# Splitting the adaLN scale-and-shift of the transposed activations between the Vector and Scalar engines

A Trainium2 kernel in raw Bass, reviewed for correctness before it was run.

## The reference

~~~python
import math
import jax, jax.numpy as jnp
from jax import lax
import numpy as np
D_MODEL = 1024
BATCH = 1
SEQ = 1024
DEPTH = 2
GLA_HEADS = 4
GLA_DV = D_MODEL // 8
GLA_DK = GLA_DV // 2
GLA_LOWRANK = 16
GLA_TAU = 16.0
GLA_CHUNK = 64
DIFF_HEADS = 4
DIFF_DV = D_MODEL // 8
DIFF_DQK = DIFF_DV // 2
Q_BLOCK = 128
REL_BUCKETS = 32
REL_MAX_DIST = 128
MIX_WIDTH = GLA_HEADS * GLA_DV + DIFF_HEADS * DIFF_DV
D_FF = -(-8 * D_MODEL // (3 * 256)) * 256
RMS_EPS = 1e-6
IN_SIZES = [
    GLA_HEADS * GLA_DK,
    GLA_HEADS * GLA_DK,
    GLA_HEADS * GLA_DV,
    GLA_HEADS * GLA_DV,
    GLA_LOWRANK,
    DIFF_HEADS * 2 * DIFF_DQK,
    DIFF_HEADS * 2 * DIFF_DQK,
    DIFF_HEADS * DIFF_DV,
]
IN_WIDTH = sum(IN_SIZES)
IN_SPLITS = [int(s) for s in np.cumsum(IN_SIZES)[:-1]]
kernel_name = "hymba_gla_diffattn_t5bias_sandwich_adaln"
def rms_norm(x, g):
    xf = x.astype(jnp.float32)
    y = xf * lax.rsqrt(jnp.mean(xf * xf, axis=-1, keepdims=True) + RMS_EPS)
    return (y * g.astype(jnp.float32)).astype(x.dtype)
def t5_bucket(rel):
    max_exact = REL_BUCKETS // 2
    n = jnp.maximum(rel, 0)
    nf = jnp.maximum(n, 1).astype(jnp.float32)
    large = max_exact + (jnp.log(nf / max_exact) / math.log(REL_MAX_DIST / max_exact)
                         * (REL_BUCKETS - max_exact)).astype(jnp.int32)
    large = jnp.minimum(large, REL_BUCKETS - 1)
    return jnp.where(n < max_exact, n, large)
def gla_chunked(q, k, v, log_a):
    B, S, H, dk = q.shape
    dv = v.shape[-1]
    C = GLA_CHUNK
    N = S // C
    def blk(t):
        return t.astype(jnp.float32).reshape(B, N, C, H, t.shape[-1]).transpose(0, 3, 1, 2, 4)
    q, k, v, log_a = blk(q) * (dk ** -0.5), blk(k), blk(v), blk(log_a)
    b = jnp.cumsum(log_a, axis=3)
    b_last = b[:, :, :, -1:, :]
    q_e = q * jnp.exp(b)
    k_e = k * jnp.exp(-b)
    causal = jnp.tril(jnp.ones((C, C), dtype=bool))
    a_intra = jnp.where(causal, jnp.einsum('bhncd,bhnjd->bhncj', q_e, k_e), 0.0)
    o_intra = jnp.einsum('bhncj,bhnjv->bhncv', a_intra, v)
    u = jnp.einsum('bhncd,bhncv->bhndv', k * jnp.exp(b_last - b), v)
    decay = jnp.exp(b_last[:, :, :, 0, :])
    def step(state, inp):
        u_n, d_n = inp
        return d_n[..., None] * state + u_n, state
    _, s_prev = lax.scan(step, jnp.zeros((B, H, dk, dv), jnp.float32),
                         (jnp.moveaxis(u, 2, 0), jnp.moveaxis(decay, 2, 0)))
    s_prev = jnp.moveaxis(s_prev, 0, 2)
    o = o_intra + jnp.einsum('bhncd,bhndv->bhncv', q_e, s_prev)
    return o.transpose(0, 2, 3, 1, 4).reshape(B, S, H, dv)
def diff_attention(q, k, v, rel_bias, lam):
    S = q.shape[1]
    scale = DIFF_DQK ** -0.5
    bias_tab = rel_bias.astype(jnp.float32)
    outs = []
    for i in range(S // Q_BLOCK):
        q0 = i * Q_BLOCK
        end = q0 + Q_BLOCK
        s = jnp.einsum('bqhmd,bkhmd->bhmqk', q[:, q0:end], k[:, :end]).astype(jnp.float32) * scale
        rel = jnp.arange(q0, end)[:, None] - jnp.arange(end)[None, :]
        bias = jnp.transpose(bias_tab[t5_bucket(rel)], (2, 0, 1))
        s = s + bias[None, :, None]
        s = jnp.where(rel >= 0, s, -jnp.inf)
        p = jax.nn.softmax(s, axis=-1)
        a = p[:, :, 0] - lam * p[:, :, 1]
        outs.append(jnp.einsum('bhqk,bkhv->bqhv', a.astype(v.dtype), v[:, :end]))
    return jnp.concatenate(outs, axis=1)
def token_mixer(h, w_in, w_gla_gate, b_gla_gate, gla_norm, diff_lambda, diff_norm,
                rel_bias, w_out, lam_init):
    B, S, _ = h.shape
    proj = h @ w_in
    gq, gk, gv, gr, ga, dq, dk, dv = jnp.split(proj, IN_SPLITS, axis=-1)
    log_a = jax.nn.log_sigmoid((ga @ w_gla_gate + b_gla_gate).astype(jnp.float32)) / GLA_TAU
    o_g = gla_chunked(gq.reshape(B, S, GLA_HEADS, GLA_DK), gk.reshape(B, S, GLA_HEADS, GLA_DK),
                      gv.reshape(B, S, GLA_HEADS, GLA_DV), log_a.reshape(B, S, GLA_HEADS, GLA_DK))
    o_g = rms_norm(o_g, gla_norm) * jax.nn.silu(gr.reshape(B, S, GLA_HEADS, GLA_DV).astype(jnp.float32))
    lf = diff_lambda.astype(jnp.float32)
    lam = jnp.exp(jnp.sum(lf[0] * lf[1])) - jnp.exp(jnp.sum(lf[2] * lf[3])) + lam_init
    o_d = diff_attention(dq.reshape(B, S, DIFF_HEADS, 2, DIFF_DQK), dk.reshape(B, S, DIFF_HEADS, 2, DIFF_DQK),
                         dv.reshape(B, S, DIFF_HEADS, DIFF_DV), rel_bias, lam)
    o_d = rms_norm(o_d.astype(jnp.float32), diff_norm) * (1.0 - lam_init)
    o = jnp.concatenate([o_g.reshape(B, S, -1), o_d.reshape(B, S, -1)], axis=-1).astype(h.dtype)
    return o @ w_out
def swiglu(h, w_gate_up, w_down):
    gate, up = jnp.split(h @ w_gate_up, 2, axis=-1)
    return (jax.nn.silu(gate) * up) @ w_down
def setup_inputs(seed: int = 0) -> dict:
    key = jax.random.key(seed)
    ks = jax.random.split(key, 16)
    f32 = jnp.float32
    nrm = lambda k, shape, s: jax.random.normal(k, shape, f32) * s
    return {
        "x": nrm(ks[0], (BATCH, SEQ, D_MODEL), 1.0),
        "c": nrm(ks[1], (BATCH, D_MODEL), 1.0),
        "w_mod": nrm(ks[2], (DEPTH, D_MODEL, 6 * D_MODEL), 0.5 * D_MODEL ** -0.5),
        "b_mod": nrm(ks[3], (DEPTH, 6 * D_MODEL), 0.02),
        "norm_gains": 1.0 + nrm(ks[4], (DEPTH, 4, D_MODEL), 0.05),
        "w_in": nrm(ks[5], (DEPTH, D_MODEL, IN_WIDTH), D_MODEL ** -0.5),
        "w_gla_gate": nrm(ks[6], (DEPTH, GLA_LOWRANK, GLA_HEADS * GLA_DK), GLA_LOWRANK ** -0.5),
        "b_gla_gate": nrm(ks[7], (DEPTH, GLA_HEADS * GLA_DK), 0.1),
        "gla_norm": 1.0 + nrm(ks[8], (DEPTH, GLA_DV), 0.05),
        "diff_lambda": nrm(ks[9], (DEPTH, 4, DIFF_DQK), 0.1),
        "diff_norm": 1.0 + nrm(ks[10], (DEPTH, DIFF_DV), 0.05),
        "rel_bias": nrm(ks[11], (REL_BUCKETS, DIFF_HEADS), 0.5),
        "w_out": nrm(ks[12], (DEPTH, MIX_WIDTH, D_MODEL), MIX_WIDTH ** -0.5),
        "w_gate_up": nrm(ks[13], (DEPTH, D_MODEL, 2 * D_FF), D_MODEL ** -0.5),
        "w_down": nrm(ks[14], (DEPTH, D_FF, D_MODEL), D_FF ** -0.5),
    }
def reference(x, c, w_mod, b_mod, norm_gains, w_in, w_gla_gate, b_gla_gate, gla_norm,
              diff_lambda, diff_norm, rel_bias, w_out, w_gate_up, w_down):
    cond = jax.nn.silu(c)
    for l in range(DEPTH):
        lam_init = 0.8 - 0.6 * math.exp(-0.3 * l)
        mod = (cond @ w_mod[l] + b_mod[l])[:, None, :]
        sh1, sc1, g1, sh2, sc2, g2 = jnp.split(mod, 6, axis=-1)
        h = rms_norm(x, norm_gains[l, 0]) * (1.0 + sc1) + sh1
        y = token_mixer(h, w_in[l], w_gla_gate[l], b_gla_gate[l], gla_norm[l], diff_lambda[l],
                        diff_norm[l], rel_bias, w_out[l], lam_init)
        x = x + g1 * rms_norm(y, norm_gains[l, 1])
        h = rms_norm(x, norm_gains[l, 2]) * (1.0 + sc2) + sh2
        y = swiglu(h, w_gate_up[l], w_down[l])
        x = x + g2 * rms_norm(y, norm_gains[l, 3])
    return x
_drawn_inputs = setup_inputs
def setup_inputs(seed=0):
    import zlib
    import numpy as np
    out = dict(_drawn_inputs(seed))
    spreads = {}
    factors = {'b_gla_gate': 3.736, 'gla_norm': 4.142, 'diff_lambda': 4.811, 'diff_norm': 3.144}
    for name, (base, spread) in spreads.items():
        noise = np.random.default_rng([zlib.crc32(name.encode()), seed]).standard_normal(out[name].shape)
        drawn = base * np.exp(spread * noise) if base else spread * noise
        out[name] = __import__('jax').numpy.asarray(drawn.astype(out[name].dtype))
    for name, factor in factors.items():
        out[name] = (out[name] * factor).astype(out[name].dtype)
    return out
~~~

## The kernel before

This version passed the check below.

Parts that the change does not touch are left out, as marked.

~~~python
import math
import numpy as np
import concourse.bass as bass
from concourse import mybir
from contextlib import ExitStack
F32 = mybir.dt.float32
F32R = mybir.dt.float32r
ACT = mybir.ActivationFunctionType
ALU = mybir.AluOpType
AX = mybir.AxisListType
D = 1024
S = 1024
L = 2
P = 128
KT = D // P
NT = S // P
HALF = 512
LOW = 16
DK = 64
DV = 128
CH = 64
HEADS = 4
FF = -(-8 * D // (3 * 256)) * 256
JT = FF // P
W_IN = 3088
C_GQ, C_GK, C_GV, C_GR, C_GA, C_DQ, C_DV = 0, 256, 512, 1024, 1536, 1552, 2576
EPS = 1e-6
BUCKETS, MAX_DIST = 32, 128
MASKED = -3.0e38
NEAR = 2 * P
N_GA, N_GK0, N_WG, N_GK1, N_GQ0, N_GQ1 = range(6)
N_GV = 6
N_GR = N_GV + 4
N_DQK = N_GR + 4
N_DV = N_DQK + 8
N_OUT = N_DV + 4
N_FF = N_OUT + 2 * KT
N_DOWN = N_FF + 2 * JT
SLOTS = N_DOWN + 2 * JT
MODS = 6 * KT
SLOT = KT * P
assert SLOTS % 2 == 0
P_A, P_B, P_G = 0, 8, 16
P_GN, P_DN, P_LAM, P_BG, NPAR = 48, 49, 50, 51, 53
R_BM, R_GAIN, R_REST, NKEPT = 0, MODS, MODS + 4 * KT, MODS + 4 * KT + 5
MOD1 = 2 * KT
MOD2 = MODS - MOD1
MRING = 4
C_ID, C_MASK, C_LAM = 0, P, 2 * P
NCONST = 2 * P + 2 * L
NROW = 2 * (KT * 4) + 2 * L
def layer_constants():
    c = np.zeros((P, NCONST), np.float32)
    j, q = np.arange(P)[:, None], np.arange(P)[None, :]
    c[:, C_ID:C_ID + P] = j == q
    c[:, C_MASK:C_MASK + P] = (j <= q) & (j // CH == q // CH)
    for l in range(L):
        lam = 0.8 - 0.6 * math.exp(-0.3 * l)
        c[:, C_LAM + 2 * l] = lam
        c[:, C_LAM + 2 * l + 1] = 1.0 - lam
    exact = BUCKETS // 2
    hot = np.zeros((BUCKETS + 1, 3 * P), np.float32)
    for at in range(3 * P - 1):
        d = 2 * P - 1 - at
        n = max(d, 0)
        b = n if n < exact else min(BUCKETS - 1, exact + int(
            np.float32(np.log(np.float32(n) / np.float32(exact)))
            / np.float32(math.log(MAX_DIST / exact)) * np.float32(BUCKETS - exact)))
        hot[b, at] += 1.0
        hot[BUCKETS - 1, at] -= 1.0
        if d < 0:
            hot[BUCKETS, at] = 1.0
    return c, hot
def build(nc, x, c, w_mod, b_mod, gains, w_in, w_gate, b_gate, gla_norm, lam_w, diff_norm,
          rel_bias, w_out, w_gu, w_down, consts, onehot, skew, out):
    ctx = ExitStack()
    with ctx:
        def sb(name, shape, dt=F32):
            return ctx.enter_context(nc.sbuf_tensor(name, shape, dt))
        def sem(name):
            return ctx.enter_context(nc.semaphore(name))
        hT = sb("hT", [P, 2, KT, S], F32R)
        wsp = sb("wsp", [P, 2, 2, SLOT], F32R)
        raw = sb("raw", [P, 2, SLOT])
        F = sb("F", [P, JT * S])
        W = sb("W", [P, 5 * 1024])
        cst = sb("cst", [P, NCONST])
        ones = sb("ones", [P, P])
        kept = sb("kept", [P, L, NKEPT])
        cur = sb("cur", [P, NPAR])
        gaT = sb("gaT", [LOW, 2, S], F32R)
        cond = sb("cond", [P, KT])
# ... lines 93 to 95 left out
        ps = ctx.enter_context(nc.psum_tensor("ps", [P, 8, 512], F32))
# ... lines 97 to 99 left out
        Fp, Fat, Fbias = 16384, 20480, 21504
        Fx, Fxn, Fv4, Fj = 0, 8192, 16384, 20480
        gb = W[:, 0:1024]
        xt = [W[:, 1024:2048], W[:, 2048:3072]]
# ... lines 104 to 119 left out
        next_ring = [F[:, (JT - 2 + z) * S:(JT - 1 + z) * S] for z in range(2)]
        next_sums = W[:, 3072:3072 + MOD1 * P]
        rows_in, lam_in = F[:, 21504:21760], F[:, 21760:22272]
        bias_rows = W[:, 0:HEADS * 3 * P]
        cols, lam_prod = W[:, 1536:1792], W[:, 1792:2048]
        hot, hot_bias, rel = W[:, 2048:2432], W[:, 4480:4992], W[:, 4992:4992 + HEADS]
        mod_first = ([F[:, 8192 + 2048 * z:10240 + 2048 * z] for z in range(6)]
                     + [W[:, 2432:4480], raw.rearrange("p r n -> p (r n)")])
        S_SS, S_MS, S_RS = 0, 24, 48
        S_GSS, S_GMS, S_GRS = 72, 76, 80
        A_NM, A_R, A_RI, A_CO = 0, 16, 32, 48
        s_cst, s_small, s_ones, s_mh = sem("s_cst"), sem("s_small"), sem("s_ones"), sem("s_mh")
        s_xcopy = sem("s_xcopy")
        s_raw = [sem("s_raw0"), sem("s_raw1")]
        s_hi, s_lo = sem("s_hi"), sem("s_lo")
        s_pe = sem("s_pe")
        s_rows, s_cols, s_cond = sem("s_rows"), sem("s_cols"), sem("s_cond")
        s_mf = [sem(f"s_mf{k}") for k in range(KT)]
        s_mfd = sem("s_mfd")
        s_mo = [sem(f"s_mo{r}") for r in range(MRING)]
        s_mn = [sem(f"s_mn{r}") for r in range(2)]
        s_mp, s_ma = sem("s_mp"), sem("s_ma")
        s_mod, s_modv, s_par = sem("s_mod"), sem("s_modv"), sem("s_par")
        s_lp, s_lr, s_le = sem("s_lp"), sem("s_lr"), sem("s_le")
        s_rx, s_rb, s_rbs, s_skew = sem("s_rx"), sem("s_rb"), sem("s_rbs"), sem("s_skew")
        s_cur = sem("s_cur")
        s_bias = sem("s_bias")
        s_xl = [sem(f"s_xl{i}") for i in range(4)]
        s_xr = [sem("s_xr0"), sem("s_xr1")]
        s_n1ss, s_n1ms, s_n1rs = sem("s_n1ss"), sem("s_n1ms"), sem("s_n1rs")
        s_yss, s_yms, s_yrs = sem("s_yss"), sem("s_yms"), sem("s_yrs")
        s_n2ss, s_n2ms, s_n2rs = sem("s_n2ss"), sem("s_n2ms"), sem("s_n2rs")
        s_y, s_yu = sem("s_y"), sem("s_yu")
        s_xs = sem("s_xs")
        s_st = [sem("s_st0"), sem("s_st1")]
        s_xn, s_tr, s_v = sem("s_xn"), sem("s_tr"), sem("s_v")
        s_hh, s_hl = sem("s_hh"), sem("s_hl")
        s_gah, s_gal = sem("s_gah"), sem("s_gal")
        s_zb, s_ab, s_ez, s_ln = sem("s_zb"), sem("s_ab"), sem("s_ez"), sem("s_ln")
        s_lg = sem("s_lg")
        s_tev = sem("s_tev")
        s_nt = sem("s_nt")
        s_gv, s_gr, s_dv = sem("s_gv"), sem("s_gr"), sem("s_dv")
        s_gz = sem("s_gz")
        s_gs0 = sem("s_gs0")
        s_gsc, s_gD, s_gE, s_gC = sem("s_gsc"), sem("s_gD"), sem("s_gE"), sem("s_gC")
        s_gA, s_gd, s_gU, s_gS = sem("s_gA"), sem("s_gd"), sem("s_gU"), sem("s_gS")
        s_gO, s_gsq, s_gss, s_gms = sem("s_gO"), sem("s_gsq"), sem("s_gss"), sem("s_gms")
        s_grs, s_gG, s_gvt = sem("s_grs"), sem("s_gG"), sem("s_gvt")
        s_oT, s_ov = sem("s_oT"), sem("s_ov")
        s_oh, s_ol = sem("s_oh"), sem("s_ol")
        s_qz, s_fin = sem("s_qz"), sem("s_fin")
        s_q, s_qk, s_ba, s_mx = sem("s_q"), sem("s_qk"), sem("s_ba"), sem("s_mx")
        s_ex, s_rc, s_co, s_ad = sem("s_ex"), sem("s_rc"), sem("s_co"), sem("s_ad")
        s_at, s_ate, s_pv = sem("s_at"), sem("s_ate"), sem("s_pv")
        s_asq, s_ams, s_ars, s_on = sem("s_asq"), sem("s_ams"), sem("s_ars"), sem("s_on")
        s_dg, s_gbp, s_gb = sem("s_dg"), sem("s_gbp"), sem("s_gb")
        s_yt = sem("s_yt")
        s_f1, s_f2 = sem("s_f1"), sem("s_f2")
        s_ah, s_al = sem("s_ah"), sem("s_al")
        block = ctx.enter_context(nc.Block())
        CREDIT = 2
        def raw_in(l, n):
            return l * (8 * SLOTS) + 16 * (n // 2 + 1)
        def kn(a):
            return a.rearrange("p (k n) -> p k n", k=KT)
        def tile_of_pairs(base, i, r):
            return F[:, base:base + 2 * S].rearrange("p (a n) -> p a n", a=2)[
                :, :, bass.ds(i * (2 * P) + r * P, P)]
        def head_of_hT(m, h):
            return hT[:, m].rearrange("p k s -> p (k s)")[:, bass.ds(h * S, S)]
# ... lines 191 to 202 left out
        def _(sp):
# ... lines 204 to 230 left out
            with sp.Fori(0, L) as l:
                def load(g, r, dst, src):
                    sp.wait_ge(s_lo, g + 1)
                    apart(sp)
                    sp.dma_start(dst, src).then_inc(s_raw[r], 16)
                def columns(n, c0, w=P):
                    r = n % 2
                    load(l * SLOTS + n, r,
                         raw[:, r, 0:KT * w].rearrange("p (k n) -> p k n", k=KT),
                         win[:, l, :, bass.ds(c0, w)])
                def own_mods(share):
                    for q in share:
# ... lines 243 to 253 left out
                columns(N_GK1, C_GK + P)
                sp.wait_ge(s_xn, l * 16 + 8)
                apart(sp)
                own_mods(range(MRING))
                columns(N_GQ0, C_GQ)
                columns(N_GQ1, C_GQ + P)
                def rows4(n0, c0):
                    for i in range(4):
                        n = n0 + i
                        load(l * SLOTS + n, n % 2,
                             raw[:, n % 2, :].rearrange("p (k n) -> p k n", k=2),
                             win[:, l, 2 * i:2 * i + 2, c0:c0 + 512])
                        own_mods(ring_after(n) if n < N_DQK else [])
                rows4(N_GV, C_GV)
                rows4(N_GR, C_GR)
# ... lines 269 to 377 left out
        def _(act):
            def hi(l, n, np_=P, w=SLOT):
                r = n % 2
                act.wait_ge(s_raw[r], raw_in(l, n))
                act.wait_ge(s_pe, l * SLOTS + n + 1)
                nc.scalar.activation(wsp[0:np_, r, 0, 0:w], raw[0:np_, r, 0:w],
                                     ACT.Copy).then_inc(s_hi, 1)
            def hi_dyn(l, n0, i):
                r = n0 % 2
                act.wait_ge(s_raw[r], l * (8 * SLOTS) + i * 16 + 16 * (n0 // 2 + 1))
                act.wait_ge(s_pe, l * SLOTS + i * 2 + (n0 + 1))
                nc.scalar.activation(wsp[:, r, 0, :], raw[:, r, :], ACT.Copy).then_inc(s_hi, 1)
            def hi_ff(l, i, q):
                n0 = N_FF + q + 2
                r = n0 % 2
                act.wait_ge(s_raw[r], l * (8 * SLOTS) + i * 32 + 16 * (n0 // 2 + 1))
                act.wait_ge(s_pe, l * SLOTS + i * 4 + (n0 + 1))
                nc.scalar.activation(wsp[:, r, 0, :], raw[:, r, :], ACT.Copy).then_inc(s_hi, 1)
            def pair(r):
                return ps[:, 2 * r:2 * r + 2, :].rearrange("p a b -> p (a b)")
            act.wait_ge(s_cols, 1)
            nc.scalar.activation(cond[:], cols[:, 72:80], ACT.Silu).then_inc(s_cond, 1)
            act.wait_ge(s_lr, 1)
            nc.scalar.activation(ast[:, 4:8], ast[:, 0:4], ACT.Exp).then_inc(s_le, 1)
            with act.Fori(0, L) as l:
                hi(l, 0, P, KT * LOW)
                hi(l, 1)
                for i in range(4):
                    act.wait_ge(s_xl[i], l * 32 + 16)
                    for t in (2 * i, 2 * i + 1):
                        if t:
                            act.wait_ge(s_n1ss, l * 8 + t)
                        nc.scalar.activation(F[:, Fj:Fj + D], F[:, Fx + D * t:Fx + D * t + D],
                                             ACT.Square, accum_out=st[:, S_SS + t:S_SS + t + 1]
                                             ).then_inc(s_n1ss, 1)
                def hT_hi(c0, t):
                    act.wait_ge(s_v, l * 16 + c0 + t + 1)
                    nc.scalar.activation(hT[:, 0, :, t * P:t * P + P],
                                         F[:, Fv4 + D * (t % 4):Fv4 + D * (t % 4) + D]
                                         .rearrange("p (k n) -> p k n", k=KT),
                                         ACT.Copy).then_inc(s_hh, 1)
                for t in range(NT):
                    hT_hi(0, t)
                act.wait_ge(s_pe, l * SLOTS + 1 + CREDIT)
                hi(l, N_WG, LOW, 256)
                nc.scalar.activation(gaT[:, 0, :], pair(0)[0:LOW], ACT.Copy).then_inc(s_gah, 1)
                for n, dst in ((N_GK0, Fgk), (N_WG, None), (N_GK1, Fgk + S), (N_GQ0, Fgq),
                               (N_GQ1, Fgq + S)):
                    act.wait_ge(s_pe, l * SLOTS + n + 1 + CREDIT)
                    hi(l, n + 2)
                    if dst is not None:
                        b = {N_GK0: 1, N_GK1: 0, N_GQ0: 1, N_GQ1: 0}[n]
                        nc.scalar.activation(F[:, dst:dst + S], pair(b), ACT.Copy).then_inc(s_tev, 1)
                act.wait_ge(s_zb, l * 4 + 4)
                nc.scalar.activation(W[:, 0:2048], F[:, Flg:Flg + 2048], ACT.Abs).then_inc(s_ab, 1)
                act.wait_ge(s_ab, l + 1)
                nc.scalar.activation(W[:, 2048:4096], W[:, 0:2048], ACT.Exp, scale=-1.0
                                     ).then_inc(s_ez, 1)
                act.wait_ge(s_ez, l + 1)
                nc.scalar.activation(W[:, 0:2048], W[:, 2048:4096], ACT.Ln, bias=1.0
                                     ).then_inc(s_ln, 1)
                for n in range(N_GV, N_GV + 4):
                    hi(l, n + 2)
                for n in range(N_GR, N_GR + 4):
                    hi(l, n + 2)
                for t in range(NT):
                    if t < NT - 1:
                        act.wait_ge(s_nt, l * 21 + 7 + t + 1)
                    else:
                        act.wait_ge(s_pe, l * SLOTS + N_GR + 4 + CREDIT)
                    nc.scalar.activation(F[:, Fg + 512 * t:Fg + 512 * t + 512], ps[:, t, :],
                                         ACT.Silu).then_inc(s_gr, 1)
                def gla_exps(i, r, at):
                    act.wait_ge(s_gD, at + 1)
                    C = tile_of_pairs(Flg, i, r)
                    nc.scalar.activation(We[0].rearrange("p (a n) -> p a n", a=2), C, ACT.Exp,
                                         scale=1.0 / 16.0)
                    nc.scalar.activation(We[1].rearrange("p (a n) -> p a n", a=2), C, ACT.Exp,
                                         scale=-1.0 / 16.0)
                    nc.scalar.activation(We[2], Wd, ACT.Exp, scale=-1.0 / 16.0).then_inc(s_gE, 1)
                def gla_tile(i, r, at, more):
                    act.wait_ge(s_gd, at + 1)
                    nc.scalar.activation(Wvt, F[:, bass.ds(i * 1024 + (Fv + r * 512), 512)],
                                         ACT.Copy).then_inc(s_gvt, 1)
                    hi_dyn(l, N_DQK + r + 2, i)
                    nc.scalar.activation(F[:, bass.ds(i * (2 * S) + (Fq + r * S), S)], pair(r),
                                         ACT.Copy).then_inc(s_tev, 1)
                    if more is not None:
# ... lines 466 to 477 left out
                def oT_hi(h, gain):
                    act.wait_ge(s_oT, l * 8 + h + 1)
                    nc.scalar.activation(hT[:, 0, h, :], pair(3), ACT.Copy,
                                         scale=cur[:, gain:gain + 1]).then_inc(s_oh, 1)
                for h in range(HEADS):
                    oT_hi(h, P_GN)
                with act.Fori(0, HEADS) as h:
# ... lines 485 to 490 left out
                    for m in range(2):
                        rows = slice(DK * m, DK * m + DK)
                        last = nc.scalar.activation(Wq[m][rows], F[rows, bass.ds(h * S + Fq, S)],
                                                    ACT.Copy, scale=DK ** -0.5)
                    last.then_inc(s_q, 1)
                    def exps(u):
                        b, m = u // 2, u % 2
                        n = (b + 1) * P
                        act.wait_ge(s_at, 1 + g0 + (groups_before(b - 1) if b >= 2 else 0))
                        act.wait_ge(s_mx, u0 + u + 1)
                        at = Fp + 2048 * (b % 2) + 1024 * m
                        nc.scalar.activation(F[:, at:at + n], pair(u % 3)[:, 0:n], ACT.Exp,
                                             bias=ast[:, A_NM + u:A_NM + u + 1],
                                             accum_out=ast[:, A_R + u:A_R + u + 1]
                                             ).then_inc(s_ex, 1)
# ... lines 506 to 541 left out
                def new_y(j, t, junk):
                    if t % 4 < 3:
                        act.wait_ge(s_y, l * 12 + 3 * (j // 4) + t % 4 + 1)
                    else:
                        end = N_OUT + KT * (j // 4 + 1) if j < 8 else N_DOWN + JT * (j // 4 - 1)
                        act.wait_ge(s_pe, l * SLOTS + end + CREDIT)
                    nc.scalar.activation(junk, pair(t % 4), ACT.Square,
                                         accum_out=st[:, S_SS + 8 + t:S_SS + 9 + t]
                                         ).then_inc(s_yss, 1)
# ... lines 551 to 555 left out
                for g in range(2):
# ... lines 557 to 559 left out
                    for i in range(4):
                        t = 4 * g + i
                        scratch(t, t if i == 0 else t - 1)
                        new_y(t, t, F[:, Fj:Fj + D])
                        if i:
# ... lines 565 to 570 left out
                with act.Fori(0, JT // 2) as i:
                    for jj in range(2):
# ... lines 573 to 575 left out
                        nc.scalar.activation(W[:, 1024 + 1024 * jj:2048 + 1024 * jj],
                                             pair(2 * jj), ACT.Silu).then_inc(s_f1, 1)
                        hi_ff(l, i, 2 * jj + 1)
                def a_hi(g, k, r, count):
# ... lines 580 to 603 left out
        def _(dve):
            v = nc.vector
            def pair(r):
                return ps[:, 2 * r:2 * r + 2, :].rearrange("p a b -> p (a b)")
            def lo(l, n, np_=P, w=SLOT):
# ... lines 609 to 652 left out
            for l in range(L):
# ... lines 654 to 658 left out
                                       cst[:, C_LAM + 2 * l:C_LAM + 2 * l + 1],
                                       ast[:, 4 + 2 * l:4 + 2 * l + 1], ALU.subtract, ALU.subtract)
                v.tensor_copy(kept[:, l, o + P_GN:o + P_GN + 1], cols[:, 64 + l:65 + l])
                v.tensor_scalar(kept[:, l, o + P_DN:o + P_DN + 1], cols[:, 66 + l:67 + l],
                                cst[:, C_LAM + 2 * l + 1:C_LAM + 2 * l + 2], None, ALU.mult)
                last = v.tensor_copy(kept[:, l, o + P_BG:o + P_BG + 2],
                                     cols[:, 68 + 2 * l:70 + 2 * l])
            last.then_inc(s_par, 1)
            dve.wait_ge(s_par, 1)
            def norm_columns(s, m, gain):
                v.tensor_copy(cur[:, 24 * s + P_B:24 * s + P_B + KT], m[:, 0:KT])
                return v.scalar_tensor_tensor(cur[:, 24 * s + P_A:24 * s + P_A + KT],
                                              m[:, KT:2 * KT], 1.0, gain, ALU.add, ALU.mult)
            dve.wait_ge(s_mfd, 1)
            v.tensor_tensor(Wmod[:, 0:MOD1], ps[:, 0, 0:MOD1], kept[:, 0, R_BM:R_BM + MOD1],
                            ALU.add).then_inc(s_modv, 1)
            dve.wait_ge(s_modv, 1)
            norm_columns(0, Wmod, kept[:, 0, R_GAIN:R_GAIN + KT]).then_inc(s_par, 1)
            dve.wait_ge(s_skew, 16)
            dve.wait_ge(s_par, 2)
            with dve.Fori(0, L) as l:
                v.tensor_copy(cur[:, P_GN:NPAR], kept[:, l, R_REST:NKEPT]).then_inc(s_cur, 1)
                lo(l, 0, P, KT * LOW)
                lo(l, 1)
                dve.wait_ge(s_n1ss, l * 8 + 8)
                v.tensor_scalar(st[:, S_MS:S_MS + 8], st[:, S_SS:S_SS + 8], 1.0 / D, EPS,
                                ALU.mult, ALU.add).then_inc(s_n1ms, 1)
                dve.wait_ge(s_n1rs, l + 1)
                for t in range(NT):
                    v.tensor_scalar(F[:, Fxn + D * t:Fxn + D * t + D], F[:, Fx + D * t:Fx + D * t + D],
                                    st[:, S_RS + t:S_RS + t + 1], None, ALU.mult).then_inc(s_xn, 1)
                dve.wait_ge(s_cur, l + 1)
                def hT_v(c0, t):
                    dve.wait_ge(s_tr, l * 16 + c0 + t + 1)
                    a = P_A + (24 if c0 else 0)
                    for k in range(KT):
                        o = Fv4 + D * (t % 4) + P * k
                        last = v.tensor_scalar(F[:, o:o + P], pair(t % 4)[:, P * k:P * k + P],
                                               cur[:, a + k:a + k + 1], cur[:, a + KT + k:a + KT + k + 1],
                                               ALU.mult, ALU.add)
                    last.then_inc(s_v, 1)
                def hT_lo(c0, t):
                    dve.wait_ge(s_hh, l * 16 + c0 + t + 1)
                    v.tensor_tensor(hT[:, 1, :, t * P:t * P + P],
                                    kn(F[:, Fv4 + D * (t % 4):Fv4 + D * (t % 4) + D]),
                                    hT[:, 0, :, t * P:t * P + P].bitcast(F32),
                                    ALU.subtract).then_inc(s_hl, 1)
                def norm_out(c0):
                    for t in range(NT + 1):
                        if t < NT:
                            hT_v(c0, t)
                        if t:
                            hT_lo(c0, t - 1)
                norm_out(0)
                def lo_sums(m):
                    lo(l, m)
                    for q in own_share(m):
                        dve.wait_ge(s_mp, l * MODS + q + 1)
                        v.tensor_reduce(own_sum[q], own_ring[q % MRING].rearrange(
                            "p (k n) -> p n k", k=KT), AX.X, ALU.add).then_inc(s_mod, 1)
                lo(l, N_WG, LOW, 256)
                dve.wait_ge(s_gah, l + 1)
                v.tensor_tensor(gaT[:, 1, :], pair(0)[0:LOW], gaT[:, 0, :].bitcast(F32),
                                ALU.subtract).then_inc(s_gal, 1)
                lo_sums(N_GK0 + 2)
                lo_sums(N_WG + 2)
                for i in range(4):
                    o = Flg + 512 * i
                    v.tensor_scalar(F[:, o:o + 512], ps[:, 4 + i, :],
                                    cur[:, P_BG + i // 2:P_BG + i // 2 + 1], None,
                                    ALU.add).then_inc(s_zb, 1)
                lo_sums(N_GK1 + 2)
# ... lines 731 to 737 left out
                for t in range(NT):
                    if t < NT - 1:
                        dve.wait_ge(s_nt, l * 21 + t + 1)
                    else:
                        dve.wait_ge(s_pe, l * SLOTS + N_GV + 4 + CREDIT)
                    v.tensor_copy(F[:, Fv + 512 * t:Fv + 512 * t + 512], ps[:, t, :]
# ... lines 744 to 816 left out
                gains_l = kept[:, l, R_GAIN:R_GAIN + 4 * KT]
                v.tensor_tensor(cur[:, P_G:P_G + KT], Wmod[:, 0:KT], gains_l[:, KT:2 * KT],
                                ALU.mult)
                norm_columns(1, Wmod[:, KT:3 * KT], gains_l[:, 2 * KT:3 * KT])
                v.tensor_tensor(cur[:, 24 + P_G:24 + P_G + KT], Wmod[:, 3 * KT:4 * KT],
                                gains_l[:, 3 * KT:4 * KT], ALU.mult).then_inc(s_par, 1)
                dve.wait_ge(s_par, l * 2 + 3)
                apart(dve)
                with dve.Fori(0, NT // 2 - 1) as i:
# ... lines 826 to 832 left out
                for t in range(NT):
                    if t < NT - 1:
                        dve.wait_ge(s_nt, l * 21 + 14 + t + 1)
                    else:
                        dve.wait_ge(s_pe, l * SLOTS + N_DV + 4 + CREDIT)
                    v.tensor_copy(F[:, Fv + 512 * t:Fv + 512 * t + 512], ps[:, t, :]
                                  ).then_inc(s_dv, 1)
                def oT_lo(h, gain):
                    dve.wait_ge(s_oh, l * 8 + h + 1)
                    v.scalar_tensor_tensor(hT[:, 1, h, :], pair(3), cur[:, gain:gain + 1],
                                           hT[:, 0, h, :].bitcast(F32), ALU.mult,
                                           ALU.subtract).then_inc(s_ol, 1)
# ... lines 845 to 850 left out
                with dve.Fori(0, HEADS) as h:
                    u0 = l * 64 + h * 16
                    b0 = l * 32 + h * 8
                    def maxes(u):
                        n = (u // 2 + 1) * P
                        w = min(n, NEAR)
                        dve.wait_ge(s_qk, 1 + u0 + u + 1)
                        near = pair(u % 3)[:, n - w:n]
                        v.tensor_tensor(near, near, F[:, bass.ds(h * NEAR + (Fbias + NEAR - w), w)],
                                        ALU.add).then_inc(s_ba, 1)
                        dve.wait_ge(s_ba, u0 + u + 1)
                        v.tensor_reduce(ast[:, A_NM + u:A_NM + u + 1], pair(u % 3)[:, 0:n], AX.X,
                                        ALU.max, negate=True).then_inc(s_mx, 1)
                    def combine(b):
# ... lines 865 to 870 left out
                        v.tensor_scalar(ast[:, A_CO + b:A_CO + b + 1], ast[:, A_R + i:A_R + i + 1],
                                        ast[:, A_RI + i + 1:A_RI + i + 2], cur[:, P_LAM:P_LAM + 1],
                                        ALU.mult, ALU.mult).then_inc(s_co, 1)
                        dve.wait_ge(s_co, b0 + b + 1)
# ... lines 875 to 903 left out
                def gate_row(s):
                    for k in range(KT):
                        a = P_G + 24 * s + k
                        last = v.tensor_scalar(diag[:, k, :], ident, cur[:, a:a + 1], None, ALU.mult)
                    last.then_inc(s_dg, 1)
                    dve.wait_ge(s_gbp, l * 2 + s + 1)
                    v.tensor_copy(gb, pair(0)).then_inc(s_gb, 1)
                def y_mean(j, t):
                    dve.wait_ge(s_yss, l * 16 + j + 1)
                    v.tensor_scalar(st[:, S_MS + 8 + t:S_MS + 9 + t], st[:, S_SS + 8 + t:S_SS + 9 + t],
                                    1.0 / D, EPS, ALU.mult, ALU.add).then_inc(s_yms, 1)
                def y_add(j, t, tmp, xtile):
                    dve.wait_ge(s_yrs, l * 16 + j + 1)
                    if j >= 1:
                        dve.wait_ge(s_xs, l * 16 + j)
                    v.scalar_tensor_tensor(tmp, pair(t % 4), st[:, S_RS + 8 + t:S_RS + 9 + t], gb,
                                           ALU.mult, ALU.mult).then_inc(s_yu, 1)
                    dve.wait_ge(s_yu, 1 + l * 16 + j + 1)
                    v.tensor_tensor(xtile, xtile, tmp, ALU.add).then_inc(s_xs, 1)
                def x_norm(t):
# ... lines 924 to 928 left out
                    v.tensor_scalar(F[:, Fxn + D * t:Fxn + D * t + D], F[:, Fx + D * t:Fx + D * t + D],
                                    st[:, S_RS + 16 + t:S_RS + 17 + t], None, ALU.mult
                                    ).then_inc(s_xn, 1)
                gate_row(0)
                dve.wait_ge(s_gb, l * 2 + 1)
# ... lines 934 to 950 left out
                def gate_up(i, jj):
# ... lines 952 to 955 left out
                    v.tensor_tensor(F[:, bass.ds(i * 2048 + jj * 1024, 1024)],
                                    W[:, 1024 + 1024 * jj:2048 + 1024 * jj], pair(2 * jj + 1),
                                    ALU.mult).then_inc(s_f2, 1)
                with dve.Fori(0, MOD1 // 2) as i:
# ... lines 960 to 973 left out
                dve.wait_ge(s_modv, l * 2 + 3)
                norm_columns(0, Wmod, kept[:, L - 1, R_GAIN:R_GAIN + KT]).then_inc(s_par, 1)
                dve.wait_ge(s_par, l * 2 + 4)
                gate_row(1)
                dve.wait_ge(s_gb, l * 2 + 2)
# ... lines 979 to 1002 left out
        def _(pe):
            mm = nc.tensor.matmul
            def pair(r):
                return ps[:, 2 * r:2 * r + 2, :].rearrange("p a b -> p (a b)")
            def three(o, a, b, start, stop):
                mm(o, a(0), b(0), start=start, stop=False)
                mm(o, a(0), b(1), start=False, stop=False)
                return mm(o, a(1), b(0), start=False, stop=stop)
            pe.wait_ge(s_cst, 16)
            pe.wait_ge(s_small, 16 * 9)
            nc.tensor.transpose(ps[:, 1, 0:80], rows_in[0:80, 0:P], ident[0:80, 0:80])
            nc.tensor.transpose(ps[:, 1, P:P + L * MODS], rows_in[0:L * MODS, P:2 * P],
                                ident[0:L * MODS, 0:L * MODS]).then_inc(s_rows, 1)
            pe.wait_ge(s_rx, 2)
            for h in range(HEADS):
                mm(ps[:, 2 + h, 0:3 * P], hot_bias[0:BUCKETS + 1, P * h:P * h + P],
                   hot[0:BUCKETS + 1], start=True, stop=True).then_inc(s_rb, 1)
            pe.wait_ge(s_cond, 1)
            for k in range(KT):
                pe.wait_ge(s_mf[k], 16)
                for j in range(MOD1):
                    last = mm(ps[:, 0, j:j + 1], mod_first[k][:, j * P:j * P + P],
                              cond[:, k:k + 1],
                              start=(k == 0 and j == 0), stop=(k == KT - 1),
                              skip_group_check=True)
            last.then_inc(s_mfd, 1)
            pe.wait_ge(s_ones, 1)
            pe.wait_ge(s_modv, 1)
            with pe.Fori(0, L) as l:
                def split(n):
                    pe.wait_ge(s_lo, l * SLOTS + n + 1 + CREDIT)
                def norm_tr(c0, t):
                    pe.wait_ge(s_xn, l * 16 + c0 + t + 1)
                    if t >= 4:
                        pe.wait_ge(s_v, l * 16 + c0 + t - 3)
                    elif c0:
                        pe.wait_ge(s_yu, 1 + l * 16 + 4 + t + 1)
                    else:
                        pe.wait_ge(s_yu, 1 + l * 16)
                    for k in range(KT):
                        o = Fxn + D * t + P * k
                        last = nc.tensor.transpose(pair(t % 4)[:, P * k:P * k + P], F[:, o:o + P], ident)
                    last.then_inc(s_tr, 1)
                for t in range(NT):
                    norm_tr(0, t)
                def columns(n_parity, b, halves=(0, 1), w=P, m=P):
                    r = n_parity
                    for hf in halves:
                        for k in range(KT):
                            last = three(pair(b)[0:m, HALF * hf:HALF * hf + HALF],
                                         lambda z: wsp[:, r, z, k * w:k * w + w],
                                         lambda z: hT[:, z, k, HALF * hf:HALF * hf + HALF],
                                         k == 0, k == KT - 1)
                    return last
                pe.wait_ge(s_hl, l * 16 + 8)
                split(N_GA)
                columns(0, 0, w=LOW, m=LOW).then_inc(s_pe, 1)
                split(N_GK0)
                columns(1, 1).then_inc(s_pe, 1)
                split(N_WG)
                pe.wait_ge(s_gal, l + 1)
                for i in range(4):
                    p, hf = i // 2, i % 2
                    last = three(ps[:, 4 + i, :], lambda z: wsp[0:LOW, 0, z, p * P:p * P + P],
                                 lambda z: gaT[:, z, hf * HALF:hf * HALF + HALF], True, True)
                last.then_inc(s_pe, 1)
                split(N_GK1)
                columns(1, 0).then_inc(s_pe, 1)
                split(N_GQ0)
                pe.wait_ge(s_tev, l * 12 + 1)
                columns(0, 1).then_inc(s_pe, 1)
# ... lines 1074 to 1148 left out
                def to_features(h, src):
                    if h:
                        pe.wait_ge(s_ol, 1 + l * 8 + h)
                    for t in range(NT):
                        last = nc.tensor.transpose(pair(3)[:, t * P:t * P + P], src(t), ident)
                    last.then_inc(s_oT, 1)
                pe.wait_ge(s_dv, l * 8 + 8)
# ... lines 1156 to 1159 left out
                with pe.Fori(0, HEADS) as h:
# ... lines 1161 to 1163 left out
                    def scores(u):
                        b, m = u // 2, u % 2
                        n = (b + 1) * P
                        pe.wait_ge(s_ex, 1 + u0 + max(0, u - 2))
                        for c0 in range(0, n, 512):
                            w = min(512, n - c0)
                            last = mm(pair(u % 3)[:, c0:c0 + w], Wq[m][:, b * P:b * P + P],
                                      F[:, bass.ds(h * S + (Fk + c0), w)],
                                      start=True, stop=True)
                        last.then_inc(s_qk, 1)
# ... lines 1174 to 1207 left out
                def gate_row(s):
                    pe.wait_ge(s_dg, l * 2 + s + 1)
                    for k in range(KT):
                        last = mm(pair(0)[:, k * P:k * P + P], ones[:], diag[:, k, :],
                                  start=True, stop=True)
                    last.then_inc(s_gbp, 1)
                    pe.wait_ge(s_gb, l * 2 + s + 1)
                def down(hs, r, first, last_k, j0, free):
                    for i in range(4):
                        if first:
                            free(i)
                        for z, zz in ((0, 0), (0, 1), (1, 0)):
                            for c in range(2):
                                last = mm(pair(i)[:, 512 * c:512 * c + 512], hs(z, i),
                                          wsp[:, r, zz, 512 * c:512 * c + 512],
                                          start=first and z == 0 and zz == 0,
# ... lines 1224 to 1238 left out
                for t in range(NT):
                    norm_tr(8, t)
                pe.wait_ge(s_hl, l * 16 + 16)
                apart(pe)
                with pe.Fori(0, JT // 2) as i:
# ... lines 1244 to 1278 left out
_INS = ["x", "c", "w_mod", "b_mod", "norm_gains", "w_in", "w_gla_gate", "b_gla_gate", "gla_norm",
        "diff_lambda", "diff_norm", "rel_bias", "w_out", "w_gate_up", "w_down"]
def kernel(**inputs):
# ... lines 1282 to 1287 left out
    for name, a in given:
# ... lines 1289 to 1291 left out
        args.append(nc.dram_tensor(f"in_{name}", a.shape, F32, kind="ExternalInput").ap())
    args.append(nc.dram_tensor("bias_rows", (HEADS, P, 3 * P), F32, kind="Internal").ap())
    out = nc.dram_tensor("out_x", (S, D), F32, kind="ExternalOutput").ap()
# ... lines 1295 to 1299 left out
~~~

## The change

After both RMS norms, each transposed token tile was scaled and shifted out of PSUM by eight Vector-engine instructions, while the Scalar engine only made the high half of the split. The change leaves the first `VK = 2` feature blocks on the Vector engine and gives the other six to the Scalar engine as `Identity` activations with per-partition scale and bias. A new semaphore `s_va` reports the Scalar engine's share. The transposes wait for both shares before they reuse a PSUM pair, and the Scalar engine waits on `s_hl` before it reuses a scratch slot. The aim is to shorten the Vector engine's critical path in both norm phases.

~~~diff
--- before.py
+++ after.py
@@ -45,8 +45,9 @@
 R_BM, R_GAIN, R_REST, NKEPT = 0, MODS, MODS + 4 * KT, MODS + 4 * KT + 5
 MOD1 = 2 * KT
 MOD2 = MODS - MOD1
 MRING = 4
+VK = 2
 C_ID, C_MASK, C_LAM = 0, P, 2 * P
 NCONST = 2 * P + 2 * L
 NROW = 2 * (KT * 4) + 2 * L
 def layer_constants():
@@ -151,9 +152,9 @@
         s_n2ss, s_n2ms, s_n2rs = sem("s_n2ss"), sem("s_n2ms"), sem("s_n2rs")
         s_y, s_yu = sem("s_y"), sem("s_yu")
         s_xs = sem("s_xs")
         s_st = [sem("s_st0"), sem("s_st1")]
-        s_xn, s_tr, s_v = sem("s_xn"), sem("s_tr"), sem("s_v")
+        s_xn, s_tr, s_v, s_va = sem("s_xn"), sem("s_tr"), sem("s_v"), sem("s_va")
         s_hh, s_hl = sem("s_hh"), sem("s_hl")
         s_gah, s_gal = sem("s_gah"), sem("s_gal")
         s_zb, s_ab, s_ez, s_ln = sem("s_zb"), sem("s_ab"), sem("s_ez"), sem("s_ln")
         s_lg = sem("s_lg")
@@ -410,8 +411,22 @@
                         nc.scalar.activation(F[:, Fj:Fj + D], F[:, Fx + D * t:Fx + D * t + D],
                                              ACT.Square, accum_out=st[:, S_SS + t:S_SS + t + 1]
                                              ).then_inc(s_n1ss, 1)
                 def hT_hi(c0, t):
+                    act.wait_ge(s_tr, l * 16 + c0 + t + 1)
+                    if t == 0:
+                        if c0 == 0:
+                            act.wait_ge(s_par, l * 2 + 2)
+                    if t >= 4:
+                        act.wait_ge(s_hl, l * 16 + c0 + t - 3)
+                    a = P_A + (24 if c0 else 0)
+                    for k in range(VK, KT):
+                        o = Fv4 + D * (t % 4) + P * k
+                        last = nc.scalar.activation(F[:, o:o + P], pair(t % 4)[:, P * k:P * k + P],
+                                                    ACT.Identity, scale=cur[:, a + k:a + k + 1],
+                                                    bias=cur[:, a + KT + k:a + KT + k + 1])
+                    last.then_inc(s_va, 1)
+                    act.wait_ge(s_va, l * 16 + c0 + t + 1)
                     act.wait_ge(s_v, l * 16 + c0 + t + 1)
                     nc.scalar.activation(hT[:, 0, :, t * P:t * P + P],
                                          F[:, Fv4 + D * (t % 4):Fv4 + D * (t % 4) + D]
                                          .rearrange("p (k n) -> p k n", k=KT),
@@ -690,9 +705,9 @@
                 dve.wait_ge(s_cur, l + 1)
                 def hT_v(c0, t):
                     dve.wait_ge(s_tr, l * 16 + c0 + t + 1)
                     a = P_A + (24 if c0 else 0)
-                    for k in range(KT):
+                    for k in range(VK):
                         o = Fv4 + D * (t % 4) + P * k
                         last = v.tensor_scalar(F[:, o:o + P], pair(t % 4)[:, P * k:P * k + P],
                                                cur[:, a + k:a + k + 1], cur[:, a + KT + k:a + KT + k + 1],
                                                ALU.mult, ALU.add)
@@ -1034,8 +1049,9 @@
                 def norm_tr(c0, t):
                     pe.wait_ge(s_xn, l * 16 + c0 + t + 1)
                     if t >= 4:
                         pe.wait_ge(s_v, l * 16 + c0 + t - 3)
+                        pe.wait_ge(s_va, l * 16 + c0 + t - 3)
                     elif c0:
                         pe.wait_ge(s_yu, 1 + l * 16 + 4 + t + 1)
                     else:
                         pe.wait_ge(s_yu, 1 + l * 16)
~~~

## The check

The check is the build for the chip, then a run in the instruction-level simulator with its race detector on. The run must end, and the outputs must be finite and agree with the reference within bounds. The ways it can end:

A. it passes
B. a data race: two accesses to the same memory (SBUF, PSUM or DRAM) that nothing orders, a PSUM bank conflict among them
C. a semaphore race: a wait that different increments can meet, or an increment or clear that is not ordered with a wait and can change what the wait sees
D. deadlock or hang: instructions wait on each other for ever, whether the build finds the cycle, the simulator stops, or the run times out
E. NaN or inf turns up in an output or on the way
F. wrong values: finite, but they differ from the reference by more than the check allows
G. a read of memory that was never written or still holds another tile's data, or an access out of bounds
H. the build refuses the kernel: no space, an operand or instruction that the hardware rules do not allow, or a check of the builder such as low-precision accumulation
I. the chip stops the program with an error

## The review, before the run

**PSUM pair `pair(t % 4)`: the place that deserves the least trust.** PE fills it with eight transposes and signals once, with `last.then_inc(s_tr, 1)`. Both consumers are released by that same value: DVE by `dve.wait_ge(s_tr, l * 16 + c0 + t + 1)` and ACT by the identical new wait.

A pair is two banks of 512 fp32, so blocks k=0..3 lie in bank 2r and k=4..7 in bank 2r+1. With `VK = 2`, DVE reads columns 0–255 of bank 2r, and ACT starts at k=2, reading columns 256–511 of the same bank on all 128 partitions. No wait orders these two groups. ACT's `act.wait_ge(s_v, ...)` comes only after its six reads, and DVE never waits for `s_va`.

At t=0 the Vector engine may still be in its `s_xn` loop, so ACT can run ahead there. From then on both engines are paced by the same `s_tr`, and the reads can overlap.

The bytes are disjoint and both sides only read, so no value is corrupted in a plain memory model. The Trainium skill's PSUM page, however, says that two engines on one bank and quadrant at once collide, with ScalarE reads against VectorE reads and disjoint columns included. `VK = 4` would have put the cut on the bank boundary. In the visible old code, ACT and DVE read one bank only through a chain, for example `s_gah` for `gaT`, `s_oh` for `oT`, `s_yrs` for y. The open question is whether the detector counts read against read.

**PE overwriting the pair.** For t>=4, `norm_tr` now waits for both `s_v` and `s_va` at `l*16+c0+t-3`, which is tile t-4 on both engines. After each phase PE waits for `s_hl` 8 or 16, which implies `s_hh` and so `s_va`. Safe.

**Scratch `Fv4`, four slots.**
- For t>=4 ACT waits for `s_hl >= l*16+c0+t-3`. That is `hT_lo(t-4)`, which itself waited for `s_hh` of t-4, so both old readers are done.
- For t<4, earlier users (`mod_first`, the FF activations, `Fp`) precede `s_tr` through PE order or through DVE order and `s_xn`.
- DVE and ACT write disjoint 128-column blocks.
- The high copy waits for `s_va` (ACT's own writes) and `s_v` (DVE's writes). `hT_lo` follows `s_hh`. Safe.

**`cur` columns.**
- For c0=0 the wait is `s_par >= 2l+2`: 2 in layer 0 from the prologue, and 4 in layer 1 from the end of layer 0.
- For c0=8 there is no direct wait. DVE passed `dve.wait_ge(s_par, l * 2 + 3)` before its `s_xn` increments, which reach ACT through PE and `s_tr`.
- Rewrites of these columns come after DVE has waited for the matching `s_hh`. Safe.

**Counts.** `s_va` rises once per tile, 16 per layer and 32 in all, from ACT alone. The waits `l*16+c0+t+1` and `l*16+c0+t-3` match. `s_hl` and `s_par` are raised only by DVE. No wait can be met by a foreign increment.

**Deadlock.** ACT at tile t needs `hT_lo(t-4)`. DVE issues that after `hT_v(t-3)`, which needs only transpose t-3. PE at t needs shares t-4. Every wait among these points to an earlier tile or to an earlier step of the same tile, and DVE's queue puts `hT_lo` only one tile behind `hT_v`, so no cycle forms.

**Build and numerics.** `Identity` computes scale·x+bias in fp32, the same formula as the DVE mult/add. Scale and bias are [128,1] fp32 columns. One more semaphore brings the listed total to about 126, of the 256 on the core, of which some are reserved. PSUM is fully written by the transposes before it is read.

Everything except the shared bank closes. The forecast rests on the bank rule being enforced for unordered reads by two engines.

Chances: A 42, B 50, C 1, D 2, E 0.5, F 1.5, G 1, H 1.5, I 0.5.

Forecast: B

## The result

The version failed with a data race.

~~~text
PsumBankConflict: PSUM bank conflict (core 0): Activation READ(ps) and the earlier DVE READ(ps) both use PSUM bank 0, partitions 0-31, and nothing orders them: the earlier instruction is DVE instruction #40 and engine Activation is only synchronized with DVE instructions through #31. Two engines may not access one 2048-byte PSUM bank within the same 32-partition quadrant at the same time, reads included and whether or not their bytes overlap (here partitions 0-127 on DVE and 0-127 on Activation): the bank is one single-ported RAM per partition and the hardware does not arbitrate. On trn2 the NEFF runs to completion and NRT reports TRAINIUM_NC_ERROR_TYPE_PSUM_COLLISION (NRT_EXEC_COMPLETED_WITH_ERR, code 1004), a colliding read can return corrupted data and a colliding Activation or DVE write is mostly dropped; measured for every pairing of a PE write, an Activation read or write and a DVE read or write in one block, clean across quadrants and across banks. Order the two with a semaphore wait, or put them on different banks. (neuron-cc's scheduler fences such pairs, in a pass concourse does not run; Tile serializes the accesses to each PSUM bank.)
Prior Instruction I-2673 : DVE TensorScalarPtr out=[dt.float32@F_set+16512:[[22528, 128], [1, 128]]] in=[dt.float32@ps_set+128:[[4096, 128], [1, 128]], dt.float32@cur_set+1:[[53, 128], [1, 1]], dt.float32@cur_set+9:[[53, 128], [1, 1]]] op0=AluOpType.mult reverse0=False op1=AluOpType.add reverse1=False apply_transpose=False is_tensor_scalar_addr=False is_scalar_tensor_tensor=False is_tensor_tensor_scan=False negate_second_output=False  update:S[s_v]++1
Current Instruction I-1311 : ACT Activation wait:S[s_par]>=R[Activation_tmp_1308] out=[dt.float32@F_set+16640:[[22528, 128], [1, 128]]] in=[dt.float32@ps_set+256:[[4096, 128], [1, 128]], dt.float32@cur_set+10:[[53, 128], [1, 1]], dt.float32@cur_set+2:[[53, 128], [1, 1]], 0] func=ActivationFunctionType.Identity 
~~~

## The repair

A later version passed the same check. Against the failing version:

~~~diff
--- before.py
+++ after.py
@@ -40,19 +40,19 @@
 MODS = 6 * KT
 SLOT = KT * P
 assert SLOTS % 2 == 0
 P_A, P_B, P_G = 0, 8, 16
 P_GN, P_DN, P_LAM, P_BG, NPAR = 48, 49, 50, 51, 53
 R_BM, R_GAIN, R_REST, NKEPT = 0, MODS, MODS + 4 * KT, MODS + 4 * KT + 5
 MOD1 = 2 * KT
 MOD2 = MODS - MOD1
 MRING = 4
-VK = 2
+VK = 4
 C_ID, C_MASK, C_LAM = 0, P, 2 * P
 NCONST = 2 * P + 2 * L
 NROW = 2 * (KT * 4) + 2 * L
 def layer_constants():
     c = np.zeros((P, NCONST), np.float32)
     j, q = np.arange(P)[:, None], np.arange(P)[None, :]
     c[:, C_ID:C_ID + P] = j == q
     c[:, C_MASK:C_MASK + P] = (j <= q) & (j // CH == q // CH)
     for l in range(L):
~~~

## Why

**The fault.** The constant `VK = 2` divides each transposed tile between two engines inside one PSUM bank. `pair(t % 4)` covers two banks of 512 fp32 columns. Feature block k sits at columns 128k to 128k+127, so blocks 0 to 3 share the first bank and blocks 4 to 7 share the second.

DVE runs `for k in range(VK):` and reads blocks 0 and 1, columns 0 to 255. ACT runs `for k in range(VK, KT):` and reads blocks 2 to 7, columns 256 to 1023. The first bank is therefore read by both engines, on all 128 partitions.

**What orders the two.** Both are released by the same value of `s_tr`, at `l * 16 + c0 + t + 1`. That orders each after the transposes, but not one after the other. ACT's `act.wait_ge(s_v, l * 16 + c0 + t + 1)` stands after its six reads, and DVE waits for no `s_va` at all. Before the change `hT_hi` waited for `s_v` first and read only the scratch in `F`, so ACT did not touch this PSUM tile.

**The message, counted out.**
- The DVE access reads `ps_set+128` and writes `F_set+16512`, which is Fv4 + 128. Its scalars are `cur_set+1` and `cur_set+9`. That is k=1 with c0=0, and its `S[s_v]++1` marks the last instruction of a `hT_v` call.
- The ACT access reads `ps_set+256` and writes `F_set+16640`, with scale `cur_set+2` and bias `cur_set+10`. That is k=2 with c0=0. It carries a wait on `s_par`, which `hT_hi` has only for t=0 and c0=0.
- Columns 128 and 256 start at bytes 512 and 1024 of a 2048-byte bank, so both lie in bank 0.

The gap from #31 to #40 fits the code. Through `s_tr`, ACT inherits the first `s_xn` multiplication. Seven more `s_xn` multiplications and the two `hT_v` instructions make nine. This assumes that waits are not numbered, which the message does not say.

**The repair.** The one changed line is `VK = 4`. DVE now reads blocks 0 to 3, exactly the first bank of the pair. ACT reads blocks 4 to 7, exactly the second. The two engines no longer share a bank within a tile.

Across the tiles of one norm phase, PE refills a pair only after `s_v` and the added `pe.wait_ge(s_va, l * 16 + c0 + t - 3)`, and the four pairs use different banks. This removes the conflict itself, not just the report, because the scale-and-shift reads of DVE and ACT no longer share a bank.

**What has nothing to do with it.** The waits on `s_hl`, `s_par` and `s_va`, the `Identity` activation with its scale and bias, and the slots at `Fv4` stand unchanged in the version that passed.

**Another cure, not run.** Moving ACT's wait on `s_v` ahead of its PSUM reads would also order the pair at `VK = 2`, but it would put the two engines in series within each tile.

**Not settled.** The message does not name the layer. The failing run shows only one report, so later tiles and the c0=8 phase rest on the code alone. How far the reads overlap in time is not shown either; the report says only that nothing orders them.

## On a chip

It would do harm if the two reads coincide: the Trainium skill's PSUM page reports that ScalarE reads against VectorE reads on one bank and quadrant raise a collision error, end the run with status 1004 and mostly return wrong data, disjoint columns included. That was measured with overlapping back-to-back streams; here one `s_tr` value releases both engines, so the reads can overlap, but this kernel was not run on a chip.

## The review in hindsight

The review named the cause and chose the right letter. The deciding step was turning the split into bank columns: "DVE reads columns 0–255 of bank 2r, and ACT starts at k=2, reading columns 256–511 of the same bank". It then found that ACT's wait on `s_v` comes too late to order the reads. It also named the cut that the repair uses, `VK = 4`.

One remark is possible as written but speaks of timing, not of ordering. "At t=0 the Vector engine may still be in its `s_xn` loop, so ACT can run ahead there" reads as if the first tile were the less exposed one. The report is on that tile: the `s_par` wait on the ACT instruction fixes t=0. The detector asks whether anything orders the accesses, not how far apart they fall in time.

The review left open whether read against read counts, and kept 42 for a pass. The message settles it with the words "reads included".

## What to carry to other kernels

When work on one PSUM tile is divided between ScalarE and VectorE, compute the bank of every slice: 512 fp32 columns make one bank. Disjoint columns and read-only access do not make a shared bank safe; the Trainium skill's PSUM page asks for guarding by bank and quadrant, and the check enforces it. Put the cut on a bank boundary, or order the two engines with a wait for the first one's last access, placed before the second one's first access. Two engines released by the same semaphore value are not ordered with each other by that wait.
